# A change to a kernel

A Trainium2 kernel in raw Bass. Each change is traced through the code before it is run; then its result is given, and at the end why.

## The inputs

From the reference program:

~~~python
D_MODEL = 1024
BATCH = 1
SEQ = 512
DEPTH = 1
DEC_BATCH = 8
DEC_SEQ = 1
PAST_LEN = 256
PAGE_SIZE = 128
HEAD_DIM = 64
H_FOX = 8
H_NSA = 8
H_KV = 2
GQA_GROUP = H_NSA // H_KV
W_FOX = H_FOX * HEAD_DIM
W_NSA = H_NSA * HEAD_DIM
W_KV = H_KV * HEAD_DIM
D_FF = 2816
CMP_STRIDE = 16
CMP_LEN = 32
CMP_RATIO = CMP_LEN // CMP_STRIDE
CMP_HIDDEN = HEAD_DIM
SLC_LEN = 64
SLC_TOPN = 16
WINDOW = 512
ROPE_THETA = 10000.0
Q_BLOCK = 128
EPS = 1e-6
NEG = -1e30
FORCE_SCORE = 1e4
N_PAGES = PAST_LEN // PAGE_SIZE
N_POOL = (5 * DEC_BATCH * N_PAGES + 3) // 4
WIN_BUF = min(WINDOW, PAST_LEN)
IN_SPLITS = (W_FOX, W_FOX, W_FOX, H_FOX, W_NSA, 6 * W_KV, 3 * H_NSA)
IN_COLS = W_FOX * 3 + H_FOX + W_NSA + 6 * W_KV + 3 * H_NSA
kernel_name = 'hymba_fox_nsa_macaron_decode_step'
~~~

The reference program's inputs, by name, type and shape:

~~~text
x_prompt: float32 [1, 512, 1024]
x_sample: float32 [8, 1, 1024]
cache_fox_kv: float32 [1, 20, 128, 2, 8, 64]
cache_fox_logf: float32 [1, 20, 128, 8]
cache_nsa_kv: float32 [1, 20, 128, 4, 2, 64]
state_nsa_win_kv: float32 [1, 8, 256, 2, 2, 64]
page_table: int32 [8, 2]
g_ffn1_pre: float32 [1, 1024]
w_ffn1_gate: float32 [1, 1024, 2816]
w_ffn1_up: float32 [1, 1024, 2816]
w_ffn1_down: float32 [1, 2816, 1024]
g_ffn1_post: float32 [1, 1024]
g_mix_pre: float32 [1, 1024]
w_in: float32 [1, 1024, 2848]
b_fox_f: float32 [1, 8]
w_cmpk_1: float32 [1, 2048, 64]
w_cmpk_2: float32 [1, 64, 64]
pe_cmpk: float32 [1, 32, 64]
w_cmpv_1: float32 [1, 2048, 64]
w_cmpv_2: float32 [1, 64, 64]
pe_cmpv: float32 [1, 32, 64]
g_fox_out: float32 [1, 512]
g_nsa_out: float32 [1, 512]
w_out: float32 [1, 1024, 1024]
g_mix_post: float32 [1, 1024]
g_ffn2_pre: float32 [1, 1024]
w_ffn2_gate: float32 [1, 1024, 2816]
w_ffn2_up: float32 [1, 1024, 2816]
w_ffn2_down: float32 [1, 2816, 1024]
g_ffn2_post: float32 [1, 1024]
~~~

## The kernel

This version passes the check below. Parts that the changes do not touch are left out, as marked.

~~~python
from contextlib import ExitStack
import numpy as np
import concourse.bass as bass
from concourse import mybir
F32 = mybir.dt.float32
F32R = mybir.dt.float32r
BF16 = mybir.dt.bfloat16
I32 = mybir.dt.int32
ALU = mybir.AluOpType
ACT = mybir.ActivationFunctionType
AX = mybir.AxisListType
P = 128
D_MODEL, SEQ, DEC, PAST, PAGE = 1024, 512, 8, 256, 128
TOK = SEQ + DEC
HALF = TOK // 2
DH, HF, HN, HKV = 64, 8, 8, 2
# ... lines 17 to 19 left out
KT = D_MODEL // P
FT = D_FF // P
QT = SEQ // P
SCALE = DH ** -0.5
GROUPS = (12, 10)
# ... lines 25 to 31 left out
N_WIN = (XLEN - CMP_LEN) // CMP_STRIDE + 1
KCMP = NEWK + N_CMP_S
ROWS = DEC * HF
WARM = (34, 28, 20)
# ... lines 36 to 50 stand in the diff
ROPED = ("nq", "cmpk", "slck", "wink")
AUXED = ROPED + ("fg", "fv", "slcv", "winv")
STACKED = ("fq", "nq", "fk", "slck", "wink")
STORED = {5 + n: ("fox", n) for n in range(8)}
STORED.update({17: ("nsa", 0), 20: ("nsa", 1), 18: ("nsa", 2), 21: ("nsa", 3), 19: ("win", 0), 22: ("win", 1)})
CONSTS = [("ident", P), ("ones", P), ("rot", P), ("cos", TOK), ("sin", TOK), ("cmask", P), ("cok", P),
# ... lines 57 to 60 left out
IT_PROJ = FFN_ITEMS
IT_OUT = IT_PROJ + NPROJ
# ... lines 63 to 65 left out
def const_columns():
    at, out = 0, {}
# ... lines 68 to 102 left out
def pairs_until(t):
    return 4 * (t + 1) if t < 4 else 16 + 8 * (t - 3)
class Step:
    def __init__(self, phase, par, m=None, i=None):
        self.kind, self.g, self.size, before, gates = phase
# ... lines 108 to 122 left out
def layer_kernel(nc, I, O):
    with ExitStack() as ctx:
        made = {}
        def sem(name):
            if name not in made:
                made[name] = ctx.enter_context(nc.semaphore(name))
            return made[name]
# ... lines 130 to 135 left out
        def since(name, stage, n):
            each, stages = signals[name]
            return n + each * stages.index(stage)
# ... lines 139 to 174 left out
        XH = dense.put("XH", [P, KT, TOK], F32R)
        xl0 = dense.at
        XL = dense.put("XL", [P, KT, TOK], F32R)
        w_at = dense.at
        RAW = dense.put("RAW", [P, 2, 2, KT * P], F32)
        WH = dense.put("WH", [P, 2, KT * P], F32R)
        WL = dense.put("WL", [P, 2, KT * P], F32R)
# ... lines 182 to 185 left out
        Y = ffn.put("Y", [P, KT, TOK], F32)
# ... lines 187 to 193 left out
        OT = att.put("OT", [P, 8, TOK], F32)
# ... lines 195 to 201 left out
        att.at = f0 + 24640
# ... lines 203 to 208 left out
        att.at = r0 + 4 * tile_b
        pa0 = att.at
        PR.insert(0, att.put("PRA", [P, 4, SEQ], F32))
        v_new = att.put("v_new", [DEC, 768], F32)
        HID = att.put("HID", [P, 2, N_WIN], F32)
# ... lines 214 to 217 left out
        VCZ = att.put("VCZ", [P, 4, P], F32)
# ... lines 219 to 232 left out
        def at(name, shape, offset):
            return nc.alloc_sbuf_tensor_at(name, shape, F32, offset=offset)
        X = at("X", [P, HKV, X_PAGES, 2, PAGE], xh0)
# ... lines 236 to 260 left out
        QBF = at("QBF", [P, 4, DEC * 32], f0)
        PCT = at("PCT", [P, 2, SEQ], f0 + 4096)
        KW = at("KW", [P, DEC, NEWK], f0 + 8192)
        VS = at("VS", [P, NPAGE, P], f0 + 8192 + 4 * DEC * NEWK)
        KD = at("KD", [P, DEC, NEWK], t0)
# ... lines 266 to 271 stand in the diff
        def const(name):
            a, b = cc[name]
# ... lines 274 to 276 left out
        def gain(name, t):
            n = KT * GAINS.index(name) + t
            return gains[:, n:n + 1]
        def halves(slot):
            return ps[:, 2 * slot:2 * slot + 2, 0:HALF]
        def two(ap):
            return ap.rearrange("p (a n) -> p a n", a=2)
# ... lines 284 to 287 left out
        def view(ap, start, dims):
            return bass.AP(ap.tensor, ap.offset + start, [list(ap.ap[0])] + dims)
# ... lines 290 to 305 left out
        used = sem("items_used")
# ... lines 307 to 309 left out
        def splitter(eng, part):
            def write(k, par, slot, count, j, width):
                if not isinstance(k, int) or k >= 2:
                    eng.wait_ge(used, k - 1)
                if part == "hi":
                    eng.wait_ge(w_raw[slot], count)
                    nc.scalar.copy(WH[:, par, 0:width], RAW[:, slot, j, 0:width]).then_inc(w_hi, 1)
                else:
                    eng.wait_ge(w_hi, k + 1)
                    nc.vector.tensor_tensor(WL[:, par, 0:width], RAW[:, slot, j, 0:width],
                                            WH[:, par, 0:width], ALU.subtract).then_inc(w_lo, 1)
# ... lines 321 to 324 left out
            def behind(f, s, e):
# ... lines 326 to 328 left out
                slot, count, j = raw_behind(f, s, e)
                width = (KT if s.kind == "gu" else GROUPS[s.g] // 2) * P
# ... lines 331 to 346 left out
        def scale_p(eng, tensor_scalar, u):
            fox, h, br, i, _ = unit(u)
# ... lines 349 to 367 left out
        def _(sp):
# ... lines 369 to 372 left out
            def stream(first, count):
                for d in range(first, first + count):
# ... lines 375 to 379 left out
                    width = I["w_" + name].shape[-1]
                    sp.dma_start(RAW[:, d % 2, 0:n, 0:width], source(name, idx, n)).then_inc(w_raw[d % 2], 16)
            def stream_ffn(f, skip):
                for phase in ffn_phases():
# ... lines 384 to 388 left out
                    width = I["w_" + name].shape[-1]
# ... lines 390 to 497 left out
        def _(act):
            split, split_behind = splitter(act, "hi")
            def finished(s, t, par, number):
                if number is None or number >= 2:
                    act.wait_ge(sem("acc"), since("acc", s, t - 1))
# ... lines 503 to 563 left out
            def stacks(j):
# ... lines 565 to 569 left out
                if kind in ("fq", "nq"):
                    nc.scalar.mul((QXF if kind == "fq" else QXN)[:, t, :], src[:, 0:SEQ], SCALE)
                    new = fq_new if kind == "fq" else nq_new
# ... lines 573 to 580 left out
                new = fk_new[:, t, :] if kind == "fk" else nk_new[:, ("slck", "wink").index(kind), :]
# ... lines 582 to 587 left out
            def late_part(j):
# ... lines 589 to 593 left out
                elif kind in AUXED:
                    act.wait_ge(sem("turned"), of_kind(j, AUXED) + 1)
                    turned = ps[:, 4, :].rearrange("p (a n) -> p a n", a=QT)
                    if kind == "fg":
                        nc.scalar.activation(gates[:, :, :], turned[:, :, 0:24], ACT.Sigmoid)
                        act.wait_ge(sem("new_cleared"), 1)
                        nc.scalar.activation(fg_new[0:24, :], TR[0:24, 0, SEQ:TOK], ACT.Sigmoid).then_inc(
# ... lines 601 to 607 left out
            def softplus():
                act.wait_ge(sem("lf_abs"), 1)
                nc.scalar.activation(LF[2][32:40, :], LF[1][32:40, :], ACT.Exp, scale=-1.0).then_inc(
# ... lines 611 to 614 left out
            def forget_out():
# ... lines 616 to 618 left out
                nc.scalar.copy(fg_new[32:40, :], LF[4][32:40, SEQ:TOK]).then_inc(sem("lf_new"), 1)
# ... lines 620 to 635 left out
            def pair_out(t):
                act.wait_ge(sem("att_pv"), pairs_until(t))
                if t >= 4:
                    act.wait_ge(sem("cmp_pv"), t - 3)
                nc.scalar.copy(OT[:, t, 0:SEQ], ps[:, 6 + t % 2, :]).then_inc(sem("att_out"), 1)
# ... lines 641 to 652 left out
                    nc.scalar.activation(weights(v)[:, 0:W], ps[:, score_bank(v), 0:W], ACT.Exp,
                                         bias=row_max[:, v:v + 1], accum_out=row_sum[:, v:v + 1]).then_inc(
                        sem("att_exp"), 1)
# ... lines 656 to 673 stand in the diff
                if m == AT_HIDDEN:
                    for n in (0, 1):
                        act.wait_ge(sem("cmp_hid"), n + 1)
                        for kv in range(HKV):
                            c = kv * N_SEG
                            q = nc.scalar.copy(HID[64 * kv:64 * kv + 64, n, :], ps[0:64, 4 + n, c:c + N_WIN])
                        q.then_inc(sem("hid_first"), 1)
                elif m == AT_CMP_KV:
                    act.wait_ge(sem("cmp_kv"), 1)
                    for kv in range(HKV):
                        for half in range(2):
                            nc.scalar.copy(KC[64 * half:64 * half + 64, kv, :], ps[64 * kv:64 * kv + 64, 4, 0:32])
                    nc.scalar.copy(kc_new[:, :], ps[:, 4, 32:160]).then_inc(sem("kc_out"), 1)
                elif m == AT_CMP_BACK:
                    act.wait_ge(sem("cmp_back"), 1)
                    nc.scalar.copy(PCT[:, 0, :], ps[:, 4, :]).then_inc(sem("cmp_pct0"), 1)
                elif m == AT_NSA_KEYS:
                    act.wait_ge(sem("d_scored"), 1)
                    nc.scalar.copy(SC[1][:, :], ps[0:ROWS, 4, 0:KCMP]).then_inc(sem("sn_out"), 1)
                elif m == AT_TURN:
                    act.wait_ge(sem("d_turned"), 1)
                    act.wait_ge(sem("pz_cleared"), 1)
                    for n in range(3):
                        for g in range(NPG):
# ... lines 698 to 705 stand in the diff
                    nc.scalar.activation(HG[:, :, :], HG[:, :, :], ACT.Exp, scale=GELU[1]).then_inc(
                        sem("gelu_exp"), 1)
                elif m == AT_CMP_SCORES + 2:
                    act.wait_ge(sem("cmp_shift"), 1)
                    nc.scalar.activation(SCM[:, :, :, :], SCM[:, :, :, :], ACT.Exp).then_inc(sem("cmp_exp"), 1)
                elif m == AT_FOX_KEYS + 1:
                    act.wait_ge(sem("d_max"), 1)
                    decode_exp(0, 0, 0, NEWK)
                elif m == AT_NSA_KEYS + 1:
                    act.wait_ge(sem("d_max"), 2)
# ... lines 716 to 743 stand in the diff
                    if m == 2:
                        ropes_free()
# ... lines 746 to 750 left out
                        exponentials(m)
                    if m in GUESTS:
# ... lines 753 to 771 stand in the diff
                finished("b", t, t % 2, t)
            after("b", "ffn2_pre")
            ffn(1, "c")
            after("c", None)
            for t in range(KT):
                act.wait_ge(sem("mixed"), since("mixed", "c", t + 1))
                act.dma_start(O["y"][:, t, :], H[:, t, :]).then_inc(sem("y_stored"), 16)
        @block.vector
        def _(dve):
            split, split_behind = splitter(dve, "lo")
            chain = {}
            def link(ins, name="dve_chain"):
                chain[name] = chain.get(name, 0) + 1
                ins.then_inc(sem(name), 1)
                dve.wait_ge(sem(name), chain[name])
            def low(s, name, t):
                dve.wait_ge(sem("xhi"), since("xhi", s, t + 1))
                src = OT if s == "o" else H
                nc.vector.scalar_tensor_tensor(out=XL[:, t, :], in0=src[:, t, :], scalar=gain(name, t),
                                               in1=XH[:, t, :], op0=ALU.mult, op1=ALU.subtract).then_inc(
                    sem("xlo"), 1)
            def token_rstd(s):
                dve.wait_ge(sem("hsq"), since("hsq", s, KT))
                link(nc.vector.tensor_tensor(Y[:, 4:6, :], Y[:, 4:6, :], Y[:, 6:8, :], ALU.add))
                nc.vector.tensor_tensor(Y[:, 4, :], Y[:, 4, :], Y[:, 5, :], ALU.add).then_inc(
                    sem("hacc"), 1)
                dve.wait_ge(sem("rstd"), since("rstd", s, 1))
            def after(s, name):
                dve.wait_ge(sem("yrstd"), since("yrstd", s, 1))
                for t in range(KT + 2):
                    if t < KT:
                        dve.wait_ge(sem("yg"), since("yg", s, t + 1))
                        if t >= 2:
                            dve.wait_ge(sem("mixed"), since("mixed", s, t - 1))
                        nc.vector.tensor_tensor(UT[:, t % 2, :], Y[:, t, :], GT[:, 0, :], ALU.mult).then_inc(
                            sem("normed"), 1)
                    if 1 <= t <= KT:
                        dve.wait_ge(sem("normed"), since("normed", s, t))
                        nc.vector.tensor_tensor(H[:, t - 1, :], H[:, t - 1, :], UT[:, (t - 1) % 2, :],
                                                ALU.add).then_inc(sem("mixed"), 1)
# ... lines 812 to 815 left out
            def ffn(f, s):
                def body(st):
                    k = st.M * 2 + IT_F[f]
                    if st.kind == "gu":
                        dve.wait_ge(used, k + 1)
                        nc.vector.tensor_tensor(two(GT[:, st.par, :]), halves(0), two(R1[:, :]),
                                                ALU.mult).then_inc(sem("evac"), 1)
                        split_behind(f, st, 0)
                        dve.wait_ge(used, k + 2)
                        nc.vector.tensor_tensor(two(UT[:, st.par, :]), halves(1), two(R1[:, :]),
                                                ALU.mult).then_inc(sem("evac"), 1)
                        split_behind(f, st, 1)
                        dve.wait_ge(sem("silu"), since("silu", f, st.gate + 1))
                        dve.wait_ge(sem("evac"), since("evac", f, st.M * 2 + 2))
                        if st.number is None or st.gate >= 2:
                            dve.wait_ge(sem("hid_lo"), since("hid_lo", f, st.gate - 1))
                        nc.vector.tensor_tensor(HT[:, st.par, :], ST[:, st.par, :], UT[:, st.par, :],
                                                ALU.mult).then_inc(sem("hid"), 1)
                        return
                    split_behind(f, st, 0)
                    dve.wait_ge(used, k + 2)
                    if st.g == 0:
                        nc.vector.tensor_copy(two(row(Y, st.m)), halves(st.par)).then_inc(sem("evac"), 2)
                    else:
                        nc.vector.tensor_tensor(two(row(Y, st.m)), two(row(Y, st.m)), halves(st.par),
                                                ALU.add).then_inc(sem("evac"), 2)
# ... lines 842 to 957 left out
            def guest(m):
# ... lines 959 to 992 left out
                    nc.vector.tensor_copy(PCT[:, 1, :], ps[:, 5, :]).then_inc(sem("cmp_pct1"), 1)
# ... lines 994 to 1012 left out
                elif m == AT_DECODED:
# ... lines 1014 to 1019 left out
                    q.then_inc(sem("o_all"), 1)
            def follow(m):
# ... lines 1022 to 1032 left out
                if m == AT_HIDDEN + 3:
# ... lines 1034 to 1036 left out
                    nc.vector.tensor_tensor(HID[:, :, 0:N_WIN - 1], HID[:, :, 0:N_WIN - 1], HG[:, :, :],
                                            ALU.mult).then_inc(sem("cmp_gelu"), 1)
                if m == AT_CMP_SCORES:
                    nc.vector.reduce_max(cmax[:, :, :], SCM[:, :, :, :], AX.X).then_inc(sem("cmp_max"), 1)
# ... lines 1041 to 1046 left out
                if m == AT_PICK + 1:
                    dve.wait_ge(sem("qb_cleared"), 1)
                    for odd in (0, 1):
# ... lines 1050 to 1052 left out
                        for kv in range(HKV):
                            q = nc.vector.tensor_copy(
                                view(QBN[64 * kv:64 * kv + 64, :], 4 * kv + odd, [[2, 2], [128, 2], [40, 4]]),
                                view(nq_new[part, 2 * kv:2 * kv + 2, :], 0, [[DEC, 2], [4, 2], [1, 4]]))
                    q.then_inc(sem("qb_filled"), 1)
                if m == AT_CMP_SCORES + 3:
                    dve.wait_ge(sem("cmp_exp"), 1)
                    link(nc.vector.reduce_sum(csum[:, :, :], SCM[:, :, :, :], AX.X))
                    link(nc.vector.reciprocal(csum[:, :, :], csum[:, :, :]))
                    nc.vector.tensor_tensor(cinv[:, :, :], view(gates[:, :, :], 0, [[24, QT], [3, HN]]),
                                            csum[:, :, :], ALU.mult).then_inc(sem("cmp_inv"), 1)
                if m == AT_FOX_KEYS:
                    nc.vector.reduce_max(dmax[:, 0:1], SC[0][:, :], AX.X, negate=True).then_inc(sem("d_max"), 1)
                if m == AT_FOX_KEYS + 2:
# ... lines 1067 to 1073 stand in the diff
                    nc.vector.tensor_copy(KW[:, :, PAST], nk_new[:, 1, :]).then_inc(sem("kdw_new"), 1)
                if m == AT_NSA_KEYS:
                    dve.wait_ge(sem("sn_out"), 1)
                    nc.vector.reduce_max(dmax[:, 1:2], SC[1][:, 0:NEWK], AX.X, negate=True)
                    nc.vector.reduce_max(dmax[:, 2:3], SC[2][:, :], AX.X, negate=True)
                    nc.vector.reduce_max(dmax[:, 3:4], SC[1][:, NEWK:KCMP], AX.X, negate=True).then_inc(sem("d_max"), 1)
                if m == AT_NSA_KEYS + 2:
                    dve.wait_ge(sem("d_exp"), 4)
                    link(nc.vector.reciprocal(dinv[:, 1:4], dsum[:, 1:4]))
# ... lines 1083 to 1085 left out
                    link(q, "d_p")
                if m == AT_NSA_KEYS + 3:
                    for n in range(3):
                        nc.vector.tensor_scalar(PN[:, n, :], const("is_b")[0:ROWS, :], SC[n][:, PAST:NEWK], None,
                                                ALU.mult)
                    link(nc.vector.memset(PCX[:, :, :], 0.0))
                    nc.vector.tensor_tensor(PCX[:, :, 0:N_CMP_S],
                                            view(SC[1][:, NEWK:KCMP], 0, [[0, DEC], [1, N_CMP_S]]),
                                            view(const("is_b")[0:ROWS, :], 0, [[1, DEC], [0, N_CMP_S]]),
                                            ALU.mult).then_inc(sem("d_pn"), 1)
                if m == AT_VALUES:
# ... lines 1097 to 1106 stand in the diff
                        largest(m)
                    if m >= 3 and m not in GUESTS:
                        turn_out(dve, nc.vector.tensor_copy, 2 * (m - 3), "att_even_out")
# ... lines 1110 to 1116 left out
                    follow(m)
            project()
            dve.wait_ge(sem("lf_stored"), 16)
# ... lines 1120 to 1136 stand in the diff
            after("c", None)
        @block.gpsimd
        def _(pool):
            nc.gpsimd.memset(fg_new[:, :], 0.0)
            nc.gpsimd.memset(cumb[:, :], 0.0).then_inc(sem("new_cleared"), 1)
            def accumulate(s, t, par, number):
                if number == KT - 1:
                    return
                pool.wait_ge(sem("ysq"), since("ysq", s, t + 1))
                if number == 0:
                    nc.gpsimd.tensor_copy(ACC[:, :], SQ[:, 0, :]).then_inc(sem("acc"), 1)
                    return
                pool.wait_ge(sem("acc"), since("acc", s, t))
                nc.gpsimd.tensor_tensor(ACC[:, :], ACC[:, :], SQ[:, par, :], ALU.add).then_inc(
                    sem("acc"), 1)
            def ffn(f, s):
                def body(st):
                    if st.kind == "gu":
                        pool.wait_ge(sem("hid_hi"), since("hid_hi", f, st.gate + 1))
# ... lines 1156 to 1160 left out
            def project():
                for j in range(NPROJ):
                    if TILES[j] in ROPED:
# ... lines 1164 to 1167 left out
                        nc.gpsimd.tensor_tensor(RC[:, :], TR[:, j % 4, :], cos, ALU.mult).then_inc(
                            sem("rope_cos"), 1)
            def by_row(t):
                return view(t[:, :, :], 0, [[HN, QT], [1, HN], [0, 32]])
            def follow(m):
                if m == AT_PICK - 2:
                    pool.wait_ge(sem("att_scored"), 4 * HF)
                    nc.gpsimd.memset(QBF[:, :, :], 0.0).then_inc(sem("qb_cleared"), 1)
                    pool.wait_ge(sem("cmp_hid"), 2)
# ... lines 1177 to 1187 stand in the diff
                    pool.wait_ge(sem("cmp_scaled"), 1)
# ... lines 1189 to 1216 stand in the diff
                    for u in (2 * m, 2 * m + 1):
                        if unit(u)[3] < DVE_SCALES:
# ... lines 1219 to 1223 left out
            pool.wait_ge(used, IT_OUT)
            for g in range(HKV):
                nc.gpsimd.memset(X[0:64, g, X_PAGES - 1, :, CMP_LEN:PAGE], 0.0).then_inc(sem("cmp_cleared"), 1)
            nc.gpsimd.memset(VCZ[:, :, :], 0.0).then_inc(sem("vc_cleared"), 1)
# ... lines 1228 to 1233 left out
        def _(pe):
            def ready(k):
                pe.wait_ge(w_hi, k + 1)
                pe.wait_ge(w_lo, k + 1)
            def products(par, n, xh, xl, slot, first=True, last=True, kt0=0, arrived=None):
                for kt in range(n):
                    if arrived:
                        arrived(kt)
                    cols = slice(kt * P, kt * P + P)
                    for p, (w, x) in enumerate(((WH, xh), (WH, xl), (WL, xh))):
                        for half in (0, 1):
                            q = nc.tensor.matmul(ps[:, 2 * slot + half, 0:HALF], w[:, par, cols],
                                                 x[:, kt0 + kt, half * HALF:(half + 1) * HALF],
                                                 start=first and kt == 0 and p == 0,
                                                 stop=last and kt == n - 1 and p == 2)
                q.then_inc(used, 1)
            def all_partitions(src, slot, start=True, stop=True):
                for half in (0, 1):
                    q = nc.tensor.matmul(ps[:, 2 * slot + half, 0:HALF], ones,
                                         src[:, half * HALF:(half + 1) * HALF], start=start, stop=stop)
                return q
# ... lines 1255 to 1257 left out
            def first_operands(s, kt):
                if kt >= KT - HSQ_PE:
# ... lines 1260 to 1262 left out
                    pe.wait_ge(sem("hsq"), since("hsq", s, t + 1))
                    all_partitions(Y[:, t, :], 2, start=t == 0, stop=False)
                pe.wait_ge(sem("xlo"), since("xlo", s, kt + 1))
            def token_squares(s, kt):
                if kt == HSS_AT:
                    pe.wait_ge(sem("hacc"), since("hacc", s, 1))
                    all_partitions(Y[:, HSQ_PE, :], 2, start=False).then_inc(sem("hss"), 1)
            def output_squares(s):
                pe.wait_ge(sem("acc"), since("acc", s, KT - 1))
                all_partitions(ACC[:, :], 2, stop=False)
                pe.wait_ge(sem("ysq"), since("ysq", s, KT))
                all_partitions(SQ[:, (KT - 1) % 2, :], 2, start=False).then_inc(sem("yss"), 1)
            def ffn(f, before, s):
                def body(st):
                    k = st.M * 2 + IT_F[f]
                    known = st.number
                    if st.kind == "gu":
                        first = known == 0 and st.g == 0
                        ready(k)
                        if not first:
                            pe.wait_ge(sem("evac"), since("evac", f, st.M * 2 - (2 if known == 0 else 1)))
# ... lines 1284 to 1342 left out
            def scores(v):
                fox, _, br, i, _ = unit(v)
# ... lines 1345 to 1352 left out
                for j in (0, 1):
# ... lines 1354 to 1357 left out
                    nc.tensor.matmul(bank[:, W - P:W], identb[:, :], causalb[:, :], start=False, stop=True,
                                     skip_group_check=True).then_inc(sem("att_scored"), 1)
# ... lines 1360 to 1368 left out
            def weigh(n):
                pe.wait_ge(sem("att_even_out"), n + 1)
                pe.wait_ge(sem("att_odd_out"), n + 1)
                fox, _, br, i, t = unit(2 * n)
                first = br == 0 and i == 0
                if first and t >= 2:
                    pe.wait_ge(sem("att_out"), t - 1)
                for kb in range(i + 1):
                    for j in (0, 1):
                        h = unit(2 * n + j)[1]
                        VT, c = (VTF, h * DH) if fox else (VTN, br * P + (h // 4) * DH)
                        q = nc.tensor.matmul(ps[64 * j:64 * j + 64, 6 + t % 2, i * P:i * P + P], VT[:, kb, c:c + DH],
# ... lines 1381 to 1391 stand in the diff
            def rows_of(b):
                return slice(32 * (b // 4), 32 * (b // 4) + 32)
# ... lines 1394 to 1405 left out
            def compressed_kv():
# ... lines 1407 to 1410 left out
                nc.tensor.matmul(ps[0:32, 5, 0:P], HID[:, 1, 0:32], W2[:, 1, :], start=True, stop=True,
                                 skip_group_check=True)
                nc.tensor.matmul(ps[:, 5, P:2 * P], HID[:, 1, 32:160], W2[:, 1, :],
                                 start=True, stop=True, skip_group_check=True).then_inc(sem("cmp_kv"), 1)
# ... lines 1415 to 1476 left out
            def decode_values():
                pe.wait_ge(sem("vf_in"), 16 * NPAGE)
                for b in KF_ORDER:
                    for h in range(NPG):
                        g = b * NPG + h
                        nc.tensor.matmul(ps[ROWS * h:ROWS * h + ROWS, 4, :][rows_of(b)], only(PZ[0][:, h, :], b),
                                         VF[g // 8][:, g % 8, :], start=b % 4 == 0, stop=h == 1 and b % 4 == 3,
                                         skip_group_check=True)
                nc.tensor.matmul(ps[0:ROWS, 4, :], PNT[:, 0, :], v_new[:, 0:512], start=False,
                                 stop=True, skip_group_check=True).then_inc(sem("d_pv"), 1)
# ... lines 1487 to 1495 left out
                for n in (1, 2):
                    nc.tensor.matmul(ps[ROWS * (n - 1):ROWS * n, 5, 0:P], PNT[:, n, :],
                                     v_new[:, 384 + n * P:512 + n * P], start=False, stop=n == 2,
                                     skip_group_check=True)
                nc.tensor.matmul(ps[0:ROWS, 5, 0:P], PCZ[:, :], vc_new[:, :], start=False, stop=True,
                                 skip_group_check=True).then_inc(sem("d_pv"), 1)
# ... lines 1502 to 1506 left out
            def guest(m):
# ... lines 1508 to 1514 left out
                elif m == AT_CMP_BACK:
                    compressed_back()
                elif m == AT_PICK:
                    pick()
                elif m == AT_FOX_KEYS:
                    fox_keys()
                elif m == AT_NSA_KEYS:
                    nsa_keys_of_decode()
                elif m == AT_TURN:
                    turn_decode()
                elif m == AT_VALUES:
# ... lines 1526 to 1534 stand in the diff
                    pe.wait_ge(sem("hid_v_out"), 1)
                elif m == AT_CMP_KV:
                    pe.wait_ge(sem("kc_out"), 1)
                    pe.wait_ge(sem("vc_out"), 1)
                elif m == AT_CMP_SCORES:
                    pe.wait_ge(sem("cmp_rows_out"), 1)
                elif m == AT_CMP_BACK:
                    pe.wait_ge(sem("cmp_pct0"), 1)
                    pe.wait_ge(sem("cmp_pct1"), 1)
                elif m == AT_PICK:
                    pe.wait_ge(sem("gb_out"), 1)
                elif m == AT_FOX_KEYS:
                    pe.wait_ge(sem("sf_out"), 1)
                elif m == AT_NSA_KEYS:
                    pe.wait_ge(sem("sn_out"), 1)
                    pe.wait_ge(sem("sw_out"), 1)
                elif m == AT_TURN:
                    pe.wait_ge(sem("d_pz"), 1)
                    pe.wait_ge(sem("d_pnt"), 1)
                elif m == AT_VALUES:
# ... lines 1555 to 1562 stand in the diff
                        pe.wait_ge(sem("stack_hi"), of_kind(NPROJ, STACKED))
                        pe.wait_ge(sem("stack_lo"), 2)
                    if m < PAIRS and m - 1 not in GUESTS:
# ... lines 1566 to 1574 left out
                    if 3 <= m < PAIRS + 3:
                        turn_p(2 * (m - 3))
# ... lines 1577 to 1582 stand in the diff
            pe.wait_ge(sem("turned_out"), of_kind(NPROJ, ("fg", "fv", "slcv", "winv")))
# ... lines 1584 to 1622 stand in the diff
def positions():
    inv = (np.float32(THETA) ** (-np.arange(DH // 2, dtype=np.float32) / np.float32(DH // 2))).astype(np.float32)
    pos = np.concatenate([np.arange(SEQ), np.full(DEC, PAST)]).astype(np.float32)
    ang = np.tile(inv, P // (DH // 2))[:, None] * pos[None, :]
    rot = np.zeros((P, P), np.float32)
    for m in range(P):
        low = m % DH < DH // 2
        rot[m + (DH // 2 if low else -(DH // 2)), m] = -1.0 if low else 1.0
# ... lines 1631 to 1657 left out
def lay_out(x):
# ... lines 1659 to 1666 left out
    cols = [get("g_" + n)[0].reshape(KT, P).T for n in ("ffn1_pre", "ffn1_post", "mix_pre")]
# ... lines 1668 to 1689 left out
    tiles = [fg, w[:, 0:fox], w[:, nq:kv]] + [w[:, kv + P * n:kv + P * n + P] for n in order]
# ... lines 1691 to 1716 left out
def kernel(**inputs):
# ... lines 1718 to 1721 left out
    I = {n: nc.dram_tensor(f"in_{n}", a.shape, mybir.dt.from_np(a.dtype), kind="ExternalInput").ap()
# ... lines 1723 to 1741 left out
~~~

## The check

Each version is built for the chip and then run in the instruction-level simulator with its race detector on. The run must end, and the outputs must be finite and agree with the reference within bounds. A version can fail by a data race, a semaphore race, a deadlock, NaN or inf, wrong values, a read of memory that it has not written, or a refusal by the build. The simulator fills memory that was never written with NaN and refuses most reads of bytes that still belong to an earlier tile.

## Change 1, to the kernel above

~~~diff
--- before.py
+++ after.py
@@ -36,15 +36,20 @@
 HSQ_PE, HSS_AT = 4, 2
 DVE_SCALES = 2
 KF_ORDER = (0, 4, 1, 5, 2, 6, 3, 7)
-AT_HIDDEN, AT_CMP_KV, AT_CMP_SCORES, AT_CMP_BACK = 14, 18, 20, 27
-AT_PICK, AT_FOX_KEYS, AT_NSA_KEYS, AT_TURN, AT_VALUES, AT_DECODED, AT_SUMS = 19, 22, 25, 29, 32, 35, 40
+AT_HIDDEN, AT_CMP_KV, AT_CMP_SCORES, AT_CMP_BACK = 15, 20, 23, 30
+AT_PICK, AT_FOX_KEYS, AT_NSA_KEYS, AT_TURN, AT_VALUES, AT_DECODED = 17, 22, 26, 32, 35, 37
+CMP_LATE = 33
+OUT_SQUARES = (28, 29, 31, 32, 36, 40, 47)
+OUT_HIGH = (38, 39, 41, 42, 44, 45, 48)
+OUT_SPLIT = (43, 49)
+OUT_LOW = (41, 42, 44, 45, 48, 49, 50)
 X_PAGES = SEQ // PAGE + NPAGE + 1
 N_SEG = X_PAGES * PAGE // CMP_STRIDE
 SEGS = CMP_STRIDE // 2
 X_DIMS = [[X_PAGES * 2 * PAGE, HKV], [2 * PAGE, X_PAGES], [CMP_STRIDE, PAGE // CMP_STRIDE]]
 GELU = (0.044715, -1.5957691216057308)
 GUESTS = (AT_HIDDEN, AT_CMP_KV, AT_CMP_SCORES, AT_CMP_BACK, AT_PICK, AT_FOX_KEYS, AT_NSA_KEYS, AT_TURN, AT_VALUES,
-          AT_DECODED, AT_SUMS)
+          AT_DECODED)
 TILES = (["fg"] + ["fq"] * 4 + ["fk"] * 4 + ["fv"] * 4
          + ["nq"] * 4 + ["cmpk", "slck", "wink", "cmpv", "slcv", "winv"])
 NPROJ = len(TILES)
@@ -266,6 +271,7 @@
         on = Region(t0, 4 * tile_b)
         OR = on.put("OR", [P, 2, TOK], F32)
         OACC = on.put("OACC", [P, 2, TOK], F32)
+        OU = at("OU", [P, 2, TOK], pa0)
         osq = Region(f0 + 8192, 3 * tile_b)
         OSQ = osq.put("OSQ", [P, 3, TOK], F32)
         ps = ctx.enter_context(nc.psum_tensor("ps", [P, 8, 512], F32))
@@ -656,18 +662,21 @@
             def decode_exp(n, buf, a, b):
                 nc.scalar.activation(SC[buf][:, a:b], SC[buf][:, a:b], ACT.Exp, bias=dmax[:, n:n + 1],
                                      accum_out=dsum[:, n:n + 1]).then_inc(sem("d_exp"), 1)
-            def output_square(t):
-                dst = OACC[:, t // 4, :] if t % 4 == 0 else OSQ[:, t % 4 - 1, :]
-                nc.scalar.activation(dst, OT[:, t, :], ACT.Square).then_inc(sem("osq"), 1)
+            def output_square(t, width):
+                act.wait_ge(sem("att_out"), t + 1)
+                if t == 5:
+                    act.wait_ge(sem("oacc"), 3)
+                dst = OACC[:, t // 4, 0:width] if t % 4 == 0 else OSQ[:, t % 4 - 1, 0:width]
+                nc.scalar.activation(dst, OT[:, t, 0:width], ACT.Square).then_inc(sem("osq"), 1)
             def output_log(g):
                 act.wait_ge(sem("oss"), g + 1)
-                nc.scalar.activation(two(OR[:, g, :]), halves(2), ACT.Ln, scale=1.0 / 512,
+                nc.scalar.activation(two(OR[:, g, :]), halves(2 + g), ACT.Ln, scale=1.0 / 512,
                                      bias=const("eps")[:, 0:1]).then_inc(sem("oss_ln"), 1)
             def output_rstd(g):
                 act.wait_ge(sem("oss_ln"), g + 1)
                 nc.scalar.activation(OR[:, g, :], OR[:, g, :], ACT.Exp, scale=-0.5).then_inc(sem("orstd"), 1)
             def output_high(t):
-                act.wait_ge(sem("onormed"), t + 1)
+                act.wait_ge(sem("att_out"), t + 1)
                 nc.scalar.activation(XH[:, t, :], OT[:, t, :], ACT.Copy, scale=gain("out", t)).then_inc(
                     sem("xhi"), 1)
             def guest(m):
@@ -698,8 +707,6 @@
                             q = nc.scalar.copy(view(PZ[n][:, g, :], 0, [[128, 2], [40, 4], [1, HF]]),
                                                view(ps[:, 4, :], (n * NPG + g) * ROWS, [[32, 2], [HF, 4], [1, HF]]))
                     q.then_inc(sem("d_pz"), 1)
-                elif m == AT_SUMS:
-                    output_log(0)
             def follow(m):
                 if m == AT_HIDDEN + 2:
                     act.wait_ge(sem("gelu_arg"), 1)
@@ -716,28 +723,14 @@
                     decode_exp(1, 1, 0, NEWK)
                     decode_exp(2, 2, 0, NEWK)
                     decode_exp(3, 1, NEWK, KCMP)
-                elif m == AT_DECODED + 1:
+                if m in OUT_SQUARES:
+                    output_square(OUT_SQUARES.index(m), SEQ)
+                if m == AT_DECODED + 1:
                     act.wait_ge(sem("o_all"), 1)
-                    act.wait_ge(sem("att_out"), 5)
-                    output_square(0)
-                    output_square(1)
-                elif m == AT_DECODED + 2:
-                    output_square(2)
-                    output_square(3)
-                elif m == AT_DECODED + 3:
-                    output_square(4)
-                elif m == AT_SUMS:
-                    output_rstd(0)
-                    act.wait_ge(sem("att_out"), 6)
-                    act.wait_ge(sem("oacc"), 3)
-                    output_square(5)
-                elif m in (AT_SUMS + 1, AT_SUMS + 2):
-                    split(IT_OUT + m - AT_SUMS - 1)
-                elif AT_SUMS + 4 <= m < AT_SUMS + 8:
-                    output_high(m - AT_SUMS - 4)
-                elif m == AT_SUMS + 8:
-                    act.wait_ge(sem("att_out"), 7)
-                    output_square(6)
+                if m in OUT_HIGH:
+                    output_high(OUT_HIGH.index(m))
+                if m in OUT_SPLIT:
+                    split(IT_OUT + OUT_SPLIT.index(m))
             def attention():
                 tiles = list(range(8))
                 for m in range(PAIRS + 3):
@@ -753,19 +746,19 @@
                         guest(m)
                         turn_out(act, nc.scalar.copy, 2 * (m - 3) + 1, "att_odd_out")
                     follow(m)
-                    if tiles and m >= pairs_until(tiles[0]) + 4:
+                    if tiles and m >= pairs_until(tiles[0]) + 4 and (tiles[0] != 4 or m >= CMP_LATE):
                         pair_out(tiles.pop(0))
                 for t in tiles:
                     pair_out(t)
             project()
             nc.scalar.preload_act_table_set("natural_log_exp_and_others")
             attention()
-            act.wait_ge(sem("att_out"), 8)
-            output_square(7)
-            output_log(1)
-            output_rstd(1)
-            for t in range(4, 8):
-                output_high(t)
+            output_high(7)
+            output_square(7, TOK)
+            for g in (0, 1):
+                output_log(g)
+            for g in (0, 1):
+                output_rstd(g)
             for t in range(KT):
                 split(IT_OUT + t + 2)
                 act.wait_ge(sem("ydone_b"), t + 1)
@@ -1067,7 +1060,7 @@
                     dve.wait_ge(sem("d_exp"), 1)
                     link(nc.vector.reciprocal(dinv[:, 0:1], dsum[:, 0:1]))
                     link(nc.vector.tensor_scalar(SC[0][:, :], SC[0][:, :], dinv[:, 0:1], None, ALU.mult), "d_p")
-                if m == AT_NSA_KEYS - 1:
+                if m == AT_NSA_KEYS - 2:
                     dve.wait_ge(sem("kd_in"), 16 * NPAGE)
                     nc.vector.tensor_copy(KD[:, :, PAST], nk_new[:, 0, :])
                     dve.wait_ge(sem("kw_in"), 16)
@@ -1097,10 +1090,17 @@
                     nc.vector.reduce_sum(OS[:, 0, :], view(EF[:, :, :, :], 0, [[1, DH], [DH, 2 * HF]]), AX.X)
                     nc.vector.reduce_sum(OS[:, 1, :], view(EN[:, :, :, :], 0, [[1, DH], [DH, 2 * HKV]]),
                                          AX.X).then_inc(sem("d_o"), 1)
-                if m in (AT_SUMS + 2, AT_SUMS + 3):
-                    split(IT_OUT + m - AT_SUMS - 2)
-                if AT_SUMS + 5 <= m < AT_SUMS + 9:
-                    low("o", "out", m - AT_SUMS - 5)
+                if m == AT_DECODED + 1:
+                    new = HID[:, 0, 0:8 * DEC].rearrange("p (t b) -> p t b", b=DEC)
+                    dve.wait_ge(sem("o_all"), 1)
+                    link(nc.vector.tensor_tensor(new, OT[:, :, SEQ:TOK], OT[:, :, SEQ:TOK], ALU.mult))
+                    for g in (0, 1):
+                        nc.vector.reduce_sum(OACC[:, g, SEQ:TOK], view(HID[:, 0, :], 4 * DEC * g, [[1, DEC], [DEC, 4 - g]]),
+                                             AX.X).then_inc(sem("o_new"), 1)
+                if m in OUT_LOW:
+                    low("o", "out", OUT_LOW.index(m))
+                if m == OUT_SPLIT[0] + 3:
+                    split(IT_OUT)
             def attention():
                 for m in range(PAIRS + 3):
                     if m < PAIRS and m - 1 in GUESTS:
@@ -1120,17 +1120,14 @@
             dve.wait_ge(sem("lf_new"), 1)
             dve.wait_ge(sem("turned_out"), of_kind(NPROJ, ("fg", "fv", "slcv", "winv")))
             attention()
-            for t in range(4, 9):
-                if t < 8:
-                    dve.wait_ge(sem("orstd"), 2)
-                    nc.vector.tensor_tensor(OT[:, t, :], OT[:, t, :], OR[:, 1, :], ALU.mult).then_inc(
-                        sem("onormed"), 1)
-                if t > 4:
-                    dve.wait_ge(sem("onormed"), t)
-                    low("o", "out", t - 1)
+            low("o", "out", 7)
+            split(IT_OUT + 1)
+            dve.wait_ge(sem("orstd"), 2)
             for t in range(KT):
                 dve.wait_ge(used, IT_OUT + t + 1)
-                nc.vector.tensor_copy(two(Y[:, t, :]), halves(t % 2)).then_inc(sem("ydone_b"), 1)
+                nc.vector.tensor_tensor(two(Y[:, t, :]), halves(2 * (t % 2)), two(OR[:, 0, :]), ALU.mult)
+                link(nc.vector.tensor_tensor(two(OU[:, t % 2, :]), halves(2 * (t % 2) + 1), two(OR[:, 1, :]), ALU.mult))
+                nc.vector.tensor_tensor(Y[:, t, :], Y[:, t, :], OU[:, t % 2, :], ALU.add).then_inc(sem("ydone_b"), 1)
                 split(IT_OUT + t + 2)
             after("b", "ffn2_pre")
             ffn(1, "c")
@@ -1177,11 +1174,11 @@
                     for n in range(DEC):
                         q = nc.gpsimd.tensor_copy(KF[n][:, :, PAST], fk_new[:, :, KF_ORDER[n]])
                     q.then_inc(sem("kf_new"), 1)
-                elif m == AT_CMP_SCORES:
+                if m == AT_CMP_SCORES:
                     pool.wait_ge(sem("cmp_max"), 1)
                     nc.gpsimd.tensor_tensor(SCM[:, :, :, :], SCM[:, :, :, :], by_row(cmax), ALU.subtract).then_inc(
                         sem("cmp_shift"), 1)
-                elif m == AT_CMP_SCORES + 4:
+                if m == AT_CMP_SCORES + 4:
                     pool.wait_ge(sem("cmp_inv"), 1)
                     nc.gpsimd.tensor_tensor(SCM[:, :, :, :], SCM[:, :, :, :], by_row(cinv), ALU.mult).then_inc(
                         sem("cmp_scaled"), 1)
@@ -1189,28 +1186,20 @@
                     nc.gpsimd.tensor_tensor(SCM[:, :, :, :], SCM[:, :, :, :],
                                             view(const("cok"), 0, [[32, QT], [0, HN], [1, 32]]), ALU.mult).then_inc(
                         sem("cmp_p"), 1)
-                elif m == AT_FOX_KEYS + 1:
+                if m == AT_FOX_KEYS + 1:
                     pool.wait_ge(sem("kf_scored"), 1)
                     for n in range(3):
                         q = nc.gpsimd.memset(PZ[n][:, :, :], 0.0)
                     q.then_inc(sem("pz_cleared"), 1)
-                elif m == AT_DECODED + 2:
-                    output_sum(1)
-                    output_sum(2)
-                    output_sum(3)
-                elif m == AT_SUMS:
-                    output_sum(5)
-                elif AT_SUMS + 1 <= m < AT_SUMS + 5:
-                    t = m - AT_SUMS - 1
-                    pool.wait_ge(sem("orstd"), 1)
-                    nc.gpsimd.tensor_tensor(OT[:, t, :], OT[:, t, :], OR[:, 0, :], ALU.mult).then_inc(
-                        sem("onormed"), 1)
+                for t in (1, 2, 3, 5):
+                    if m == OUT_SQUARES[t]:
+                        output_sum(t)
             def output_sum(t):
                 g, n = t // 4, t - t // 4
                 pool.wait_ge(sem("osq"), t + 1)
                 if n > 1:
                     pool.wait_ge(sem("oacc"), n - 1)
-                nc.gpsimd.tensor_tensor(OACC[:, g, :], OACC[:, g, :], OSQ[:, t % 4 - 1, :], ALU.add).then_inc(
+                nc.gpsimd.tensor_tensor(OACC[:, g, 0:SEQ], OACC[:, g, 0:SEQ], OSQ[:, t % 4 - 1, 0:SEQ], ALU.add).then_inc(
                     sem("oacc"), 1)
             def attention():
                 for m in range(PAIRS):
@@ -1381,11 +1370,13 @@
                                              PTS[:, (2 * n + j) % PT_SLOTS, kb, :], start=first and kb == 0,
                                              stop=fox and i == QT - 1 and kb == i, skip_group_check=True)
                 q.then_inc(sem("att_pv"), 1)
-                if br == 1 and i == QT - 1:
-                    pe.wait_ge(sem("cmp_pct0"), 1)
-                    pe.wait_ge(sem("cmp_pct1"), 1)
-                    nc.tensor.matmul(ps[:, 6 + t % 2, :], VCZ[:, t - 4, :], PCT[:, (t - 4) // 2, :], start=False,
-                                     stop=True, skip_group_check=True).then_inc(sem("cmp_pv"), 1)
+                if br == 1 and i == QT - 1 and t > 4:
+                    compressed_values(t)
+            def compressed_values(t):
+                pe.wait_ge(sem("cmp_pct0"), 1)
+                pe.wait_ge(sem("cmp_pct1"), 1)
+                nc.tensor.matmul(ps[:, 6 + t % 2, :], VCZ[:, t - 4, :], PCT[:, (t - 4) // 2, :], start=False,
+                                 stop=True, skip_group_check=True).then_inc(sem("cmp_pv"), 1)
             def banks_free(m):
                 pe.wait_ge(sem("att_even_out"), m - 3)
                 pe.wait_ge(sem("att_odd_out"), m - 3)
@@ -1526,9 +1517,6 @@
                     decode_values()
                 elif m == AT_DECODED:
                     decoded()
-                elif m == AT_SUMS:
-                    pe.wait_ge(sem("oacc"), 3)
-                    all_partitions(OACC[:, 0, :], 2).then_inc(sem("oss"), 1)
             def emptied(m):
                 if m == AT_HIDDEN:
                     pe.wait_ge(sem("hid_k_out"), 1)
@@ -1555,8 +1543,6 @@
                     pe.wait_ge(sem("e_out"), 1)
                 elif m == AT_DECODED:
                     pe.wait_ge(sem("o_all"), 1)
-                elif m == AT_SUMS:
-                    pe.wait_ge(sem("oss_ln"), 1)
             def attention():
                 for m in range(PAIRS + 4):
                     if m == 16:
@@ -1577,6 +1563,8 @@
                         turn_p(2 * (m - 3) + 1)
                     if m >= 4 and m not in GUESTS:
                         weigh(m - 4)
+                    if m == CMP_LATE:
+                        compressed_values(4)
             project()
             pe.wait_ge(sem("stack_hi"), of_kind(9, STACKED))
             pe.wait_ge(sem("projected"), NPROJ)
@@ -1584,39 +1572,35 @@
             pe.wait_ge(sem("cum_ready"), 1)
             pe.wait_ge(sem("bf_ready"), 1)
             attention()
-            def operand(t, kt):
-                if t == 0:
-                    pe.wait_ge(sem("xlo"), since("xlo", "o", kt + 1))
-                cols = slice(kt * P, kt * P + P)
-                for p, (w, x) in enumerate(((WH, XH), (WH, XL), (WL, XH))):
-                    for half in (0, 1):
-                        q = nc.tensor.matmul(ps[:, 2 * t + half, 0:HALF], w[:, (IT_OUT + t) % 2, cols],
-                                             x[:, kt, half * HALF:(half + 1) * HALF],
-                                             start=kt == 0 and p == 0, stop=kt == KT - 1 and p == 2)
-                return q
-            ready(IT_OUT)
-            operand(0, 0)
-            operand(0, 1)
-            pe.wait_ge(sem("oacc"), 5)
-            all_partitions(OACC[:, 1, :], 2, stop=False)
-            pe.wait_ge(sem("osq"), 8)
-            all_partitions(OSQ[:, 2, :], 2, start=False).then_inc(sem("oss"), 1)
-            operand(0, 2)
-            operand(0, 3)
-            ready(IT_OUT + 1)
-            for kt in range(4):
-                operand(1, kt)
-            for t, kt in ((0, 4), (0, 5), (1, 4), (0, 6)):
-                operand(t, kt)
-            operand(0, 7).then_inc(used, 1)
-            operand(1, 5)
-            operand(1, 6)
-            operand(1, 7).then_inc(used, 1)
-            for t in range(2, KT):
+            def by_groups(t):
+                for g in (0, 1):
+                    if t == 1:
+                        pe.wait_ge(sem("oss_ln"), g + 1)
+                    slot = 2 * (t % 2) + g
+                    for kt in range(4 * g, 4 * g + 4):
+                        if t == 0:
+                            pe.wait_ge(sem("xlo"), since("xlo", "o", kt + 1))
+                        cols = slice(kt * P, kt * P + P)
+                        for p, (w, x) in enumerate(((WH, XH), (WH, XL), (WL, XH))):
+                            for half in (0, 1):
+                                q = nc.tensor.matmul(ps[:, 2 * slot + half, 0:HALF], w[:, (IT_OUT + t) % 2, cols],
+                                                     x[:, kt, half * HALF:(half + 1) * HALF],
+                                                     start=kt % 4 == 0 and p == 0, stop=kt % 4 == 3 and p == 2)
+                    if t == 0 and g == 0:
+                        pe.wait_ge(sem("oacc"), 3)
+                        pe.wait_ge(sem("o_new"), 2)
+                        all_partitions(OACC[:, 0, :], 2).then_inc(sem("oss"), 1)
+                        pe.wait_ge(sem("att_out"), 8)
+                        pe.wait_ge(sem("oacc"), 5)
+                        all_partitions(OACC[:, 1, :], 3, stop=False)
+                        pe.wait_ge(sem("osq"), 8)
+                        all_partitions(OSQ[:, 2, :], 3, start=False).then_inc(sem("oss"), 1)
+                q.then_inc(used, 1)
+            for t in range(KT):
                 ready(IT_OUT + t)
                 if t >= 2:
                     pe.wait_ge(sem("ydone_b"), t - 1)
-                products((IT_OUT + t) % 2, KT, XH, XL, t % 2)
+                by_groups(t)
             output_squares("b")
             keep_warm(WARM[1])
             ffn(1, "b", "c")
~~~

### Trace

1. The hunks in order.
 - Constants: guest slots move, AT_SUMS goes, and OUT_SQUARES, OUT_HIGH, OUT_SPLIT, OUT_LOW and CMP_LATE arrive.
 - Memory: `OU` [P,2,520] F32 is placed at pa0.
 - ACT: squares become 512 wide and early, logs read slots 2 and 3, `output_high` waits on att_out, and `pair_out(4)` is held to m=33.
 - DVE: the KD/KW columns move to `AT_NSA_KEYS - 2`, HID holds new-token squares, o_new is new, low and split move, and the tail scales PSUM by OR.
 - Pool: `elif` becomes `if`, sums run in columns 0:512, and the onormed work goes.
 - PE: `compressed_values(4)` runs at m=33, the AT_SUMS guest goes, and `by_groups` replaces the output products.

2. Do the new slots collide? AT_FOX_KEYS+1 = 23 = AT_CMP_SCORES on Pool, and the change to separate `if`s runs both bodies. ACT's `elif` keys are 17, 25, 23 and 27, all distinct. The printed DVE tests are `if`s: m=18 runs HIDDEN+3 and PICK+1, and m=24 runs FOX_KEYS+2 and NSA_KEYS-2, which is still the 24 of before (25-1). The compressed chain keeps its offsets (23, 25, 26, 27, 30 against 20, 22, 23, 24, 27). Pool at m=15 waits for att_scored 32, met by pair 15 on PE, then cmp_hid 2, from the PE guest of m=15.

3. Does delaying the t=4 compressed product break bank 6? Pairs 16 to 23 fill bank 6, and the last is weighed near m=27. PE then adds `VCZ[:, 0, :]` with `start=False` at m=33, after cmp_pct0 and cmp_pct1 from slot 30. Tile 5 is in bank 7. Tile 6 first touches bank 6 with pair 32 (m=36), behind `att_out` >= 5. ACT issues `pair_out(4)` at m=33, behind att_pv 24 and cmp_pv 1. Tile 5's product follows pair 31, about m=35, so cmp_pv counts tile 4 and then 5 as `t - 3` expects. ACT does m=32's `turn_out` before `pair_out` in m=33, so PE's weigh(29) gets its copies and no cycle forms.

4. Can an ACT wait on its own att_out come before its increment? pair_out falls at m = 8, 12, 16, 20, 33, 36, 44 and after the loop. Squares 0 to 6 are at 28, 29, 31, 32, 36, 40, 47, and highs 0 to 6 at 38, 39, 41, 42, 44, 45, 48. Square 3 (32) follows 20, square 4 (36) follows 33, square 6 (47) follows 44. High 6 (48) also follows 44, and high 7 stands after the leftover `pair_out(7)`. These orders hold.

5. Do OACC and OSQ land on live data? OACC is at t0+4160 inside KD, and OSQ is at f0+8192 over KW. PE reads those keys in guest 26. ACT waits for d_max 2 at m=27; that DVE increment stands behind the score evacuations (`sn_out` is printed; the SC[2] copy is not). OACC is first written at m=28 and OSQ at m=29. Whether a tensor declared in the lines left out, such as further decode values, also lies there is not shown.

6. Do the sums add up? Square 0 goes to OACC[:,0] and 1, 2, 3 to OSQ 0, 1, 2; Pool adds them, making oacc 3. Square 5 reuses OSQ 0 after `oacc` >= 3. Squares 6 and 7 follow it on ACT, so slots 1 and 2 are drained. Pool's printed list is (1, 2, 3, 5). Sum 6 is not in it, but the old printed list also lacked it while PE waited for oacc 5, so it sits in unprinted lines. Sum 5 at m=40 is within `range(PAIRS)`, PAIRS being 48 by `pairs_until(7)`.

7. Columns 512:520: DVE squares the new tokens into HID as (t, b), 64 values. The view at 4*DEC*g with [[1,DEC],[DEC,4-g]] sums t=0..3 for g=0 and t=4..6 for g=1. Tile 7 is squared over all TOK columns and added by PE from OSQ slot 2. No tile is missed or doubled. The `link` orders the square before the reductions. HID's PE readers ended at slot 20, with cmp_kv behind their evacuation. OT's new columns come from DVE, before o_all.

8. Is the deferred normalisation the same mathematics? XH + XL is gain*OT, and rstd depends only on group and token. `all_partitions` places it on every partition, so scaling each group's product by OR[:,g,:] and adding is equal. `low` waits for xhi, and OT is no longer rewritten, so the residual matches. XH is written from m=38, after ACT's o_all wait, hence after the decode values.

9. PSUM in `by_groups`: for t=0, g=0 fills banks 0-1 and g=1 banks 2-3. Sum 0 goes to banks 4-5, whose last turn copies PE awaited in weigh(47). Sum 1 goes to banks 6-7, behind att_out 8. For t=1, banks 4-5 wait for oss_ln 1 and 6-7 for oss_ln 2. From t=2, ydone_b t-1 orders reuse; both DVE scalings precede the ADD that increments. Each opening product has start at kt%4 == 0. The Trainium skill's PSUM page asks for guarding by bank and quadrant, and these waits do so. Each DVE product takes one PSUM input and one SBUF input, which that page allows.

10. Could the tail deadlock? PE needs w_hi and w_lo for IT_OUT (ACT m=43, DVE m=46) and xlo 1 to 4 (DVE by 45). Low 4, 5, 6 at 48, 49, 50 follow highs at 44, 45, 48. ACT's split(IT_OUT+1) at m=49 needs used IT_OUT, already reached. High 7 and square 7 release xlo 8 and osq 8. The logs follow oss, the rstds follow, and DVE takes orstd 2 before its loop. The chain ends.

11. Is OU safe over PRA? PRA's last reads are PE turns, before used IT_OUT+1, which DVE awaits. OU's 4160 bytes fit in PRA's 8192. The linked second product orders both inputs of the ADD, since VectorE's queue is strict FIFO.

12. OR's lifetime grows: it is now read through t=7 while Y, SQ and ACC are written for stage b. Before, it died earlier. The printed lines give neither SQ's nor ACC's address, nor Y's relative to t0 and pa0, so no overlap can be shown.

13. No printed line yields a race, a missing increment or a wrong sum. The riskiest access is OACC over KD at m=28, closed by ACT's `d_max` 2 wait at m=27. OR's longer life against the unprinted ffn layout, and tensors hidden behind step 5, are what remains. The forecast is a pass.

Verdict before the run: it passes the check (chance of passing: 77 in 100).

### Result

The version failed with a data race.

~~~text
PsumBankConflict: PSUM bank conflict (core 0): DVE READ(ps) and the earlier PE WRITE(ps) both use PSUM bank 4, partitions 0-31, and nothing orders them: the earlier instruction is PE instruction #5688 and engine DVE is only synchronized with PE instructions through #5687.
Prior Instruction I-10553 :  PE Matmult wait:S[acc]>=14 out=[dt.float32@ps_set+2048:[[4096, 128], [1, 260]]] in=[dt.float32@ACC_80_set:[[520, 128], [1, 260]], dt.float32@consts_49_set+128:[[1956, 128], [1, 128]]] start_tensor_calc=True stop_tensor_calc=False tile_size=(128, 128) tile_position=(0, 0) 
Current Instruction I-4268 : DVE TensorTensor wait:S[items_used]>=107 out=[dt.float32@Y_74_set+3640:[[4160, 128], [1, 520]]] in=[dt.float32@ps_set+2048:[[4096, 128], [512, 2], [1, 260]], dt.float32@OR_153_set:[[1040, 128], [1, 520]]] op=AluOpType.mult 
~~~

## Trying a fix

The message sets the DVE read at `ps_set+2048`, bank 4, against PE instruction #5688, which writes the same bank. The DVE line writes `Y_74_set+3640`, and 3640 = 7 * 520, so it is the t=7 product of `halves(2 * (t % 2))`, that is `halves(2)`. Its `items_used` >= 107 is `IT_OUT + 8`. The PE line reads ACC behind `acc` >= 14: it is the first product of `output_squares("b")`, into slot 2. The count `KT - 1` covers tiles 0 to 6 only, and the `ysq` wait for tile 7 comes after that write. Before the change tile 7 used slot 1; `by_groups` puts it in slots 2 and 3. PE must wait for `ydone_b` 8, behind both DVE reads, before the sums. Slots 0 and 1, used by tile 6, are already behind `ydone_b` through `acc`.

~~~diff
--- before.py
+++ after.py
@@ -1602,4 +1602,5 @@
                     pe.wait_ge(sem("ydone_b"), t - 1)
                 by_groups(t)
+            pe.wait_ge(sem("ydone_b"), KT)
             output_squares("b")
             keep_warm(WARM[1])
~~~

`ydone_b` reaches 8 with the ADD of tile 7, which the linked product precedes, so both PSUM reads end before PE writes slot 2. That ADD needs nothing from PE later than `used` at `IT_OUT + 8`, already given, so no cycle forms. The later `keep_warm` and ffn writes also follow. What remains is a second fault hidden behind this stop, such as an overlap of OR or OU with stage b or c data in left-out lines, or a value error. Chance of passing: 85 in 100.

The patched version passed the check.

The run confirms that the `ydone_b` wait orders bank 4 and that no deadlock, wrong value or second fault followed; it was not run on a chip. The patch cures the fault. The sum of ACC in `output_squares("b")` can no longer run before tile 7's evacuation, which is the order that slot 2 needs; the sum of SQ already waited for `ysq` at `KT`. That `acc` carries tile 6's `ydone_b` rests partly on left-out `ysq` lines.

## Why change 1 failed

The rule is the Trainium skill's, on its PSUM page: guard by bank and quadrant. A wait before a new write must cover the last read of that bank, not the one before it. In the loop the `ydone_b` waits stop at 6, since `t - 1` is 6 for t = 7, so the evacuations of tiles 6 and 7 are left to the waits that follow the loop. For tile 7 the ACC sum had no such wait.

Before the change the evacuation read `halves(t % 2)`, banks 0 to 3, so slot 2 was never shared with it.

A chip would be exposed too. By the same page an unordered access to one bank and quadrant can raise `PSUM_COLLISION`, and a matmul that lands first replaces the product. How often it would happen is not run.

The trace in hindsight. Step 9 went wrong. It said "From t=2, ydone_b t-1 orders reuse" and "these waits do so", but checked only reuse inside the loop. No step took `output_squares("b")`, a context line directly below the changed loop, as the next writer of slot 2. Step 12 saw stage b's SQ and ACC but asked only about SBUF addresses.

The change moved the evacuation from slots 0 and 1 to slots 0 to 3. That should have sent the check to every later user of slots 2 and 3. Step 13's "No printed line yields a race" fails with step 9; the patched version adds the wait that both steps took as given.

To carry over. When a change widens the PSUM slots that a loop uses, follow the last trip's evacuation to the next writer of each added slot after the loop, and count whether that writer's waits cover the last read of the slot or only an earlier one.
